# A change to a kernel

A Trainium2 kernel in raw Bass. Each change is traced through the code before it is run; then its result is given, and at the end why.

## The inputs

From the reference program:

~~~python
D_MODEL = 1024
BATCH = 1
SEQ = 1024
DEPTH = 1
MEM_LEN = 256
EPS = 1e-6
SB_HEADS = 16
SB_HEAD_DIM = 64
SB_WIDTH = SB_HEADS * SB_HEAD_DIM
SB_BLOCK = 128
SSD_EXPAND = 2
SSD_INNER = SSD_EXPAND * D_MODEL
SSD_HEAD_DIM = 64
SSD_HEADS = SSD_INNER // SSD_HEAD_DIM
SSD_GROUPS = 4
SSD_HEADS_PER_GROUP = SSD_HEADS // SSD_GROUPS
SSD_STATE = 128
SSD_CONV = 4
SSD_CHUNK = 128
SSD_CONV_DIM = SSD_INNER + 2 * SSD_GROUPS * SSD_STATE
MEM_HEADS = 4
MEM_HEAD_DIM = 256
MEM_WIDTH = MEM_HEADS * MEM_HEAD_DIM
N_BRANCHES = 3
D_FF = 4 * D_MODEL
IN_SIZES = (3 * SB_WIDTH, SSD_INNER, SSD_CONV_DIM, SSD_HEADS, MEM_WIDTH, N_BRANCHES * D_MODEL)
D_IN_PROJ = int(sum(IN_SIZES))
SPLIT_POINTS = tuple(int(v) for v in np.cumsum(IN_SIZES)[:-1])
kernel_name = "hybrid_gated_stickbreak_ssd_memxattn_block"
_drawn_inputs = setup_inputs
def setup_inputs(seed: int = 0) -> dict:
    key = jax.random.key(seed)
    ks = jax.random.split(key, 24)
    nrm = jax.random.normal
    f32 = jnp.float32
    def gain(k, n):
        return 1.0 + 0.05 * nrm(k, (DEPTH, n), f32)
    dt0 = jnp.exp(jax.random.uniform(ks[6], (DEPTH, SSD_HEADS), f32, minval=np.log(1e-3), maxval=np.log(1e-1)))
    dt_bias = dt0 + jnp.log(-jnp.expm1(-dt0))
    return {
        "x": nrm(ks[0], (BATCH, SEQ, D_MODEL), f32),
        "mem": nrm(ks[1], (BATCH, MEM_LEN, D_MODEL), f32),
        "norm_mix_pre": gain(ks[2], D_MODEL),
        "w_in": nrm(ks[3], (DEPTH, D_MODEL, D_IN_PROJ), f32) * D_MODEL ** -0.5,
        "conv_w": nrm(ks[4], (DEPTH, SSD_CONV, SSD_CONV_DIM), f32) * SSD_CONV ** -0.5,
        "conv_b": 0.02 * nrm(ks[5], (DEPTH, SSD_CONV_DIM), f32),
        "dt_bias": dt_bias,
        "a_log": jnp.log(jax.random.uniform(ks[7], (DEPTH, SSD_HEADS), f32, minval=1.0, maxval=16.0)),
        "d_skip": 1.0 + 0.1 * nrm(ks[8], (DEPTH, SSD_HEADS), f32),
        "ssd_norm": gain(ks[9], SSD_INNER),
        "norm_mem": gain(ks[10], D_MODEL),
        "w_mem_kv": nrm(ks[11], (DEPTH, D_MODEL, 2 * MEM_WIDTH), f32) * D_MODEL ** -0.5,
        "w_sb_out": nrm(ks[12], (DEPTH, SB_WIDTH, D_MODEL), f32) * SB_WIDTH ** -0.5,
        "w_ssd_out": nrm(ks[13], (DEPTH, SSD_INNER, D_MODEL), f32) * SSD_INNER ** -0.5,
        "w_mem_out": nrm(ks[14], (DEPTH, MEM_WIDTH, D_MODEL), f32) * MEM_WIDTH ** -0.5,
        "w_o": nrm(ks[15], (DEPTH, D_MODEL, D_MODEL), f32) * D_MODEL ** -0.5,
        "norm_mix_post": gain(ks[16], D_MODEL),
        "norm_mlp_pre": gain(ks[17], D_MODEL),
        "w_up": nrm(ks[18], (DEPTH, D_MODEL, D_FF), f32) * D_MODEL ** -0.5,
        "w_down": nrm(ks[19], (DEPTH, D_FF, D_MODEL), f32) * D_FF ** -0.5,
        "norm_mlp_post": gain(ks[20], D_MODEL),
    }
def setup_inputs(seed=0):
    import zlib
    import numpy as np
    out = dict(_drawn_inputs(seed))
    spreads = {}
    factors = {'conv_b': 16.615, 'norm_mem': 8.0, 'd_skip': 7.632, 'ssd_norm': 8.0}
    for name, (base, spread) in spreads.items():
        noise = np.random.default_rng([zlib.crc32(name.encode()), seed]).standard_normal(out[name].shape)
        drawn = base * np.exp(spread * noise) if base else spread * noise
        out[name] = __import__('jax').numpy.asarray(drawn.astype(out[name].dtype))
    for name, factor in factors.items():
        out[name] = (out[name] * factor).astype(out[name].dtype)
    return out
~~~

## The kernel

This version passes the check below. Parts that the changes do not touch are left out, as marked.

~~~python
from contextlib import ExitStack, contextmanager
from dataclasses import dataclass
from typing import Any
import concourse.bass as bass
from concourse import mybir
F32 = mybir.dt.float32
F32R = mybir.dt.float32r
ALU = mybir.AluOpType
ACT = mybir.ActivationFunctionType
AX_X = mybir.AxisListType.X
P = 128
D = 1024
KB = D // P
S = 1024
TB = S // P
HALF = 512
M = 256
MB = M // P
# ... lines 19 to 21 left out
GB = 4
MEM_HEADS = 4
MEM_SCALE = 256.0 ** -0.5
CONV = 4
# ... lines 26 to 69 left out
def norm_to_feature_major(nc, name, src, tokens, gain, xh, xl, consts):
    n_pairs = tokens // P // 2
    with stage(nc) as ctx:
        def sb(n, shape, dt=F32):
            return ctx.enter_context(nc.sbuf_tensor(f"{name}_{n}", shape, dt))
        def sem(n):
            return nc.alloc_semaphore(f"{name}_{n}")
# ... lines 77 to 91 left out
        def _(sp):
# ... lines 93 to 98 left out
        def _(act):
# ... lines 100 to 115 left out
        def _(dve):
# ... lines 117 to 140 left out
        def _(pe):
# ... lines 142 to 149 left out
class Ring:
    def __init__(self, nc, name, consts, raw, hi, lo):
        self.ones = consts["one"]
        self.raw, self.hi, self.lo = raw, hi, lo
        s = [nc.alloc_semaphore(f"{name}_{n}{i}") for n in ("loaded", "hi", "split", "used")
# ... lines 155 to 159 left out
def round_weights(nc, pool, ring, i, s):
    pool.wait_ge(ring.loaded[s], i * 16 + 16)
    pool.wait_ge(ring.used[s], i)
    nc.gpsimd.tensor_tensor(ring.hi[:, s].rearrange("p k n -> p (k n)"), ring.raw[:, s],
                            ring.ones[:].broadcast_to([P, D]), ALU.mult).then_inc(ring.hi_done[s], 1)
# ... lines 165 to 180 left out
def front(nc, ctx, a, proj, qk, kv, decay, table, dt_out, kept, xh, xl, consts):
    def sem(n):
        return nc.alloc_semaphore(f"fr_{n}")
    TILES, N_KV, Q = TB + MB, 2 * KB, KB // 2
# ... lines 185 to 188 left out
    BLOCK_PAIRS = [(b, b + 1) for b in (*range(2, Z0 + Z_EARLY, 2), *range(MQ0, G0, 2))]
# ... lines 190 to 192 left out
    FIRST_PAIR_ITEM = 2 + N_KV
    PRODUCTS = (1, 5, 2, 6, 7, 4, 3)
    T_ITEMS = (2, 5, 8, 11)
    def layout(stack, view, dt):
        def sb(n, shape, dt):
            return stack.enter_context(nc.sbuf_tensor(f"fr_{view}{n}", shape, dt))
        return {"t2": sb("t2", [P, 2, Q, HALF], dt), "t3": sb("t3", [P, 2, Q, HALF], dt), "t4": sb("t4", [P, 2, Q, HALF], dt),
                "w": sb("w", [P, RAW, D], F32), "fh": sb("fh", [P, SLOTS, D], F32R), "fl": sb("fl", [P, SLOTS, D], F32R),
                "back": sb("back", [P, 2 * BACK, HALF], dt), "sums": sb("sums", [P, 2, S], dt),
                "tiles": sb("tiles", [P, 4, S], dt), "hi": sb("hi", [P, 2, S], dt), "p1": sb("p1", [P, 2, HALF], F32)}
# ... lines 203 to 205 left out
    def small(n, shape, dt=F32):
        return ctx.enter_context(nc.sbuf_tensor(f"fr_{n}", shape, dt))
# ... lines 208 to 219 left out
    sigm = plain["hi"]
# ... lines 221 to 227 left out
    stats, gains, warm = small("stats", [P, 3, TILES]), small("gains", [P, 2, KB]), small("warm", [P, 1])
# ... lines 229 to 233 left out
    kv_tile = small("kvout", [P, 2, M])
    acc = ctx.enter_context(nc.psum_tensor("fr_ps", [P, 8, HALF], F32))
    def two_banks(b):
        return acc[:, b:b + 2].rearrange("p a n -> p (a n)")
    turned = [two_banks(4), two_banks(6)]
    ps_dtT = [acc[0:32, 3], acc[0:32, 6]]
# ... lines 240 to 246 stand in the diff
    squared, rooted, inverted, normed = sem("squared"), sem("rooted"), sem("inverted"), sem("normed")
    turned_done, gained, u_hi, u_split = sem("turned"), sem("gained"), sem("uhi"), sem("usplit")
    gains_loaded = sem("gains")
    w_loaded = [sem(f"wld{s}") for s in range(RAW)]
    first_rounded, first_w_split, first_used = sem("firstw"), sem("firstws"), sem("firstused")
    first_hi, first_lo, first_stored = sem("firsthi"), sem("firstlo"), sem("firstst")
    kv_hi, kv_split, kv_used, kv_out = (sem(n) for n in ("kvhi", "kvsplit", "kvused", "kvout"))
# ... lines 254 to 265 left out
        sem(n) for n in ("p1copied", "c11", "u2", "u3", "u4", "c22", "c21", "c12"))
# ... lines 267 to 302 left out
    def sync(sp, early_loads):
        def load_tile(i):
            if i >= 4:
                sp.wait_ge(normed, i - 3)
            src = a["x"][columns(i), :] if i < TB else a["mem"][columns(i - TB), :]
            sp.dma_start(x_tile[:, i % 4], src).then_inc(x_loaded[i % 4], 16)
        def load_item(n):
# ... lines 310 to 318 left out
            if n < 2:
                src = a["w_in"][n]
            elif n < FIRST_PAIR_ITEM:
                src = a["w_mem_kv"][n - 2]
            else:
                src = a["w_in"][BLOCK_PAIRS[(n - FIRST_PAIR_ITEM) // 2][n % 2]]
            sp.dma_start(raw_of(n), src).then_inc(w_loaded[n % RAW], 16)
        def store_kv(m):
            sp.wait_ge(kv_out, m + 1)
            sp.dma_start(kv[m], kv_tile[:, m % 2]).then_inc(kv_stored[m % 2], 16)
        def store_first():
            for b in range(2):
                sp.wait_ge(first_hi, b + 1)
                sp.dma_start(qk[0, b], hi_tiles[:, b].bitcast(F32)).then_inc(first_stored, 16)
                sp.wait_ge(first_lo, b + 1)
# ... lines 334 to 360 left out
        for dst, src in ((gains[:, 0], a["norm_mix_pre"]), (gains[:, 1], a["norm_mem"])):
# ... lines 362 to 369 left out
        for dst, src in ((wd, a["w_dt"]), (bias_row, a["dt_bias"].broadcast_to([P, 32])),
                         (a_row, a["a_log"].broadcast_to([P, 32]))):
# ... lines 372 to 397 left out
    def gpsimd(pool):
# ... lines 399 to 410 left out
        def weight_sums(c):
# ... lines 412 to 418 left out
            nc.gpsimd.tensor_tensor(sums[0], quarter_of(c, 1, 0), quarter_of(c, 1, 1), ALU.add).then_inc(summed_up, 1)
# ... lines 420 to 439 left out
        pool.wait_ge(u_split, TILES)
        nc.gpsimd.tensor_tensor(T2_raw, T3_raw, B11_raw, ALU.add).then_inc(t_far, 1)
# ... lines 442 to 445 left out
    def tensor(pe):
# ... lines 447 to 454 left out
        def piece(b, cols):
            half = cols.start // HALF
            out = acc[:, 2 * b + half, cols.start - half * HALF:cols.stop - half * HALF]
            for k in range(KB):
                for j, (l, r) in enumerate(split3((fh, xh), (fl, xl))):
                    last = nc.tensor.matmul(out, l[:, b, k * P:(k + 1) * P], r[:, k, cols],
                                            start=(k == 0 and j == 0), stop=(k == KB - 1 and j == 2))
            return last
        def pair_of(i):
# ... lines 464 to 474 stand in the diff
            for k in range(Q):
                for j, (l, r) in enumerate(split3(*zip(factor, moving))):
                    done = nc.tensor.matmul(bank(p, c), l[:, k * P:(k + 1) * P], r[:, k],
# ... lines 478 to 495 left out
            product(5, c, back_factor(S1), B12)
        def p2(c):
# ... lines 498 to 503 stand in the diff
            if c:
                pe.wait_ge(c11_made, c)
# ... lines 506 to 508 left out
        def p7(c):
            pe.wait_ge(back_split[S3], c + 1)
            if c:
# ... lines 512 to 518 stand in the diff
            if c:
                pe.wait_ge(u3_made, c)
            else:
# ... lines 522 to 530 left out
        def decays(h):
            for k in range(KB):
                for j, (l, r) in enumerate(split3((wdh, xh), (wdl, xl))):
# ... lines 534 to 538 left out
        for i in range(TB // 2):
            for n in range(2):
# ... lines 541 to 549 left out
                if 2 * i + n + 3 < TILES:
# ... lines 551 to 554 left out
        pe.wait_ge(gained, TILES)
        decays(1)
        pe.wait_ge(u_split, TILES)
        for m in range(N_KV):
            product_of_memory(m)
            if m == 3:
                pe.wait_ge(dtT_out, 2)
                pe.wait_ge(first_lo, 2)
# ... lines 563 to 585 left out
    def scalar(act):
# ... lines 587 to 600 left out
        def hi_of_first(b):
            act.wait_ge(first_used, b + 1)
            if b == 0:
                act.wait_ge(u_split, TILES)
                act.wait_ge(t_near, TB)
            nc.scalar.activation(hi_tiles[:, b], two_banks(2 * b), ACT.Copy).then_inc(first_hi, 1)
        def round_kv(m):
            n = m + 2
            act.wait_ge(w_loaded[n % RAW], loads_of(n))
            if m == 0:
                act.wait_ge(normed, TILES)
# ... lines 612 to 614 left out
                act.wait_ge(kv_used, m - 2)
            nc.scalar.activation(kv_slot(m)[0], raw_of(n), ACT.Copy).then_inc(kv_hi, 1)
        def evacuate_kv(m):
# ... lines 618 to 624 stand in the diff
                act.wait_ge(b12_stored, 32)
                act.wait_ge(dtT_done, 2)
            if n == 2:
# ... lines 628 to 633 left out
            out, src = {1: (B12[0], T1_raw), 2: (T2[0], T2_raw), 3: (T3[0], T3_raw), 4: (T4[0], T4_raw)}[n]
            nc.scalar.activation(out, src, ACT.Copy).then_inc(t_hi, 1)
# ... lines 636 to 644 left out
        def round_back(which, c):
# ... lines 646 to 652 left out
            elif which in (A22, S4):
                act.wait_ge(kv_used, N_KV)
# ... lines 655 to 675 left out
        def sigm_of_tile(c, row):
# ... lines 677 to 681 left out
            nc.scalar.activation(sigm[:, row], tiles[:, 2 * (c % 2) + row], ACT.Sigmoid).then_inc(tile_sigm, 1)
# ... lines 683 to 734 left out
    def vector(dve):
        def invert(i):
            dve.wait_ge(rooted, i + 1)
            nc.vector.reciprocal(stats[:, 2, i:i + 1], stats[:, 1, i:i + 1]).then_inc(inverted, 1)
            dve.wait_ge(inverted, i + 1)
            if i >= 2:
                dve.wait_ge(turned_done, i - 1)
            nc.vector.tensor_scalar(u[:, i % 2], x_tile[:, i % 4], stats[:, 2, i:i + 1], None,
                                    ALU.mult).then_inc(normed, 1)
        def scale_turned(i):
            dve.wait_ge(turned_done, i + 1)
            if i >= 2:
                dve.wait_ge(u_split, i - 1)
                dve.wait_ge(u_hi, i - 1)
                dve.wait_ge(raw_kept, 2 * min(i - 1, TB // 2))
            if TB // 2 <= i - 2 < TB:
                dve.wait_ge(t_near, 2 * (i - 1 - TB // 2))
            which = 0 if i < TB else 1
            nc.vector.tensor_tensor(by_block(scaled[:, i % 2]), by_block(turned[i % 2]),
                                    gains[:, which][:, :, None].broadcast_to([P, KB, P]), ALU.mult).then_inc(gained, 1)
        def rest_of_u(i):
            dve.wait_ge(u_hi, i + 1)
            hi, lo = halves_of(i)
            nc.vector.tensor_tensor(lo, by_block(scaled[:, i % 2]), hi.bitcast(F32), ALU.subtract).then_inc(u_split, 1)
        def lo_of_first(b):
            dve.wait_ge(first_hi, b + 1)
            if b == 0:
                dve.wait_ge(turned_done, TILES)
            nc.vector.tensor_tensor(first_low[:, b], two_banks(2 * b), hi_tiles[:, b].bitcast(F32),
                                    ALU.subtract).then_inc(first_lo, 1)
# ... lines 765 to 773 left out
        def rest_of_t(n):
# ... lines 775 to 777 left out
            pair, src = {1: (B12, T1_raw), 2: (T2, T2_raw), 3: (T3, T3_raw), 4: (T4, T4_raw)}[n]
            nc.vector.tensor_tensor(pair[1], src, pair[0].bitcast(F32), ALU.subtract).then_inc(t_split, 1)
# ... lines 780 to 793 left out
        def c11(c):
# ... lines 795 to 797 left out
            if c == 0:
                dve.wait_ge(kv_used, N_KV)
            nc.vector.tensor_tensor(quarter_out(c, 0, FIRST_COLS), bank(2, c), p1_kept[:, c % 2], ALU.add).then_inc(c11_made, 1)
        def make_u2(c):
            dve.wait_ge(p_done[6], c + 1)
            nc.vector.tensor_tensor(quarter_out(c, 0, LAST_COLS), bank(6, c), p1_kept[:, c % 2], ALU.add).then_inc(u2_made, 1)
        def make_u3(c):
# ... lines 805 to 807 left out
            nc.vector.tensor_tensor(quarter_out(c, 1, FIRST_COLS), bank(7, c), quarter_out(c, 0, LAST_COLS),
                                    ALU.add).then_inc(u3_made, 1)
        def make_u4(c):
            dve.wait_ge(u3_made, c + 1)
            x = quarter_out(c, 0, LAST_COLS)
            nc.vector.tensor_tensor(x, bank(5, c), x, ALU.add).then_inc(u4_made, 1)
        def c22(c):
            nc.vector.tensor_tensor(quarter_out(c, 1, LAST_COLS), bank(5, c), quarter_out(c, 1, FIRST_COLS),
                                    ALU.add).then_inc(c22_made, 1)
# ... lines 817 to 821 left out
        def c12(c):
# ... lines 823 to 825 left out
            nc.vector.tensor_tensor(x, bank(3, c), x, ALU.add).then_inc(c12_made, 1)
# ... lines 827 to 830 left out
                                    ALU.subtract).then_inc(tile_lo, 1)
        def gate_of_tile(c, row):
            dve.wait_ge(tile_sigm, gates_to(c, row))
# ... lines 834 to 852 stand in the diff
        rest_of_kv(0)
        rest_of_kv(1)
        rest_of_kv(2)
# ... lines 856 to 858 left out
        for m in range(N_KV):
            if m + 3 < N_KV:
# ... lines 861 to 863 left out
            if m == 5:
                dve.wait_ge(small_loaded, 48)
                dve.wait_ge(dt_done, 1)
                nc.vector.tensor_tensor(dt_raw[:], ps_dt, bias_row[:, None, :].broadcast_to([P, TB, 32]),
                                        ALU.add).then_inc(dt_dve, 1)
                dve.wait_ge(dt_dve, 1)
                nc.vector.tensor_scalar(capped[:], dt_raw[:], 40.0, None, ALU.min).then_inc(dt_dve, 1)
            if m == 7:
                dve.wait_ge(dt_act, 3)
                nc.vector.tensor_tensor(dt_out[:], soft[:], dt_raw[:], ALU.max).then_inc(dt_dve, 1)
                nc.vector.tensor_scalar(a_row[:], a_row[:], -1.0, None, ALU.mult).then_inc(dt_dve, 1)
                dve.wait_ge(dt_dve, 4)
                nc.vector.tensor_tensor(da_out[:], dt_out[:], a_row[:, None, :].broadcast_to([P, TB, 32]),
                                        ALU.mult).then_inc(dt_dve, 1)
# ... lines 878 to 920 left out
    def load_kept(sp):
        sp.wait_ge(p_done[5], PAIRS)
        for part, x in enumerate(B12):
# ... lines 924 to 940 left out
def stick_breaking(nc, ctx, before, w_in, conv_w, conv_b, proj, qk, y, uh, ul, consts):
    def sb(n, shape, dt=F32):
        return ctx.enter_context(nc.sbuf_tensor(f"sb_{n}", shape, dt))
    def sem(n):
# ... lines 945 to 954 stand in the diff
    ident_r, hidden_r = sb("identr", [P, P], F32R), sb("hiddenr", [P, P], F32R)
    n_conv = MQ0 - X0
    cw, cb = sb("cw", [P, n_conv, CONV]), sb("cb", [P, n_conv])
    ps_z = ctx.enter_context(nc.psum_tensor("sb_psz", [P, S], F32))
# ... lines 959 to 962 left out
    scores, beta_done, keep_done, scanned, weighted = (
        sem(n) for n in ("scores", "beta", "keep", "scanned", "weighted"))
# ... lines 965 to 968 left out
    ps_g = ctx.enter_context(nc.psum_tensor("sb_psg", [P, 2, HALF], F32))
    small_loaded, zeroed = sem("small"), sem("zeroed")
    half_done = sem("halfdone")
    drained = [sem(f"drained{h}") for h in range(2)]
    z_sigm = [sem(f"zsigm{h}") for h in range(2)]
# ... lines 974 to 984 stand in the diff
    AT_STEP = (5, 7, 9, 11, 13, 15, 17, 19)
    fill_from = [0]
    for i in range(N):
        fill_from.append(fill_from[-1] + AT_STEP[i % TB])
    event_of = [i for i in range(N) for _ in range(AT_STEP[i % TB])]
    units, at_event, upto = [], [], []
    for i in range(EVENTS):
        here = []
        if i < N and i % STEPS in (V_AT, V_AT + 1):
            here += [("v", i // STEPS, 4 * (i % STEPS - V_AT), 4)]
        n = i - LAG
# ... lines 996 to 1001 left out
    def kind_of(m):
        return kinds[m % PER]
    def begins(m):
        return event_of[m * 2 * PASSES]
    def ends(m, h):
        return event_of[m * 2 * PASSES + h * PASSES + PASSES - 1]
    def gates_before(m):
# ... lines 1009 to 1014 stand in the diff
    def row_of(m):
        return X0 + convs_before(m) if kind_of(m) == "x" else Z0 + Z_EARLY + gates_before(m)
    def load_q(sp, p, a):
        rows = slice(64 * a, 64 * a + 64)
        for half in range(2):
            to = slice(64 * half, 64 * half + 64)
            sp.dma_start(q_both[to, a].bitcast(F32), qk[half, p + Q0, rows]).then_inc(qk_loaded[a], 16)
    def load_k(sp, p, a):
        rows = slice(64 * a, 64 * a + 64)
        for half in range(2):
            to = slice(64 * half, 64 * half + 64)
            for part in range(2):
                sp.dma_start(k_twice[a][to, part].bitcast(F32), qk[part, p + K0, rows]).then_inc(qk_loaded[a], 16)
    def load_v(sp, p):
        signal, count = before.stored_at(V0 + p)
        sp.wait_ge(signal, count)
        sp.dma_start(v_raw[:], proj[V0 + p]).then_inc(v_loaded, 16)
    def load(sp, m):
# ... lines 1033 to 1035 left out
        sp.dma_start(ring.raw[:, s], w_in[row_of(m)]).then_inc(ring.loaded[s], 16)
    def early_loads(sp):
# ... lines 1038 to 1041 left out
        for dst, src in ((cw, conv_w), (cb, conv_b)):
            sp.dma_start(dst[:], src).then_inc(small_loaded, 16)
# ... lines 1044 to 1054 left out
    def sync(sp):
        def store(m):
            if kind_of(m) == "x":
                sp.wait_ge(silu_done, convs_before(m) + 1)
# ... lines 1059 to 1071 stand in the diff
                if at == V_AT + 2:
                    sp.wait_ge(turned, at_event[p * STEPS + V_AT + 1][0] + 1)
                    load_v(sp, p + 1)
# ... lines 1075 to 1080 left out
                load_q(sp, p, 1)
                load_k(sp, p, 1)
            if at == Y_LAG + 1 and p >= 1:
# ... lines 1084 to 1091 stand in the diff
    def tensor(pe):
        def turn(u):
            kind, n, j0, cnt = units[u]
            if kind == "v" and u == at_event[n * STEPS + V_AT][0]:
# ... lines 1096 to 1100 left out
                pe.wait_ge(lo_done, u - 1)
            for j in range(j0, j0 + cnt):
                if kind == "v":
# ... lines 1104 to 1110 stand in the diff
            for x in range(first, min(end, FILL * 2 * PASSES)):
                m, h, k, j = x // (2 * PASSES), x // PASSES % 2, x % PASSES // 3, x % 3
                s = m % 2
# ... lines 1114 to 1124 left out
                last = nc.tensor.matmul(ps_g[:, h], l[:, s, k], r[:, k, h * HALF:(h + 1) * HALF],
# ... lines 1126 to 1128 left out
        def score(i):
# ... lines 1130 to 1139 left out
            first = S - cols
            for c in range(0, cols, HALF):
                e = min(cols, c + HALF)
                for part in range(2):
                    if c == 0 and part:
                        nc.tensor.matmul(ps_z[:, 0:P], ident_r[:], hidden_r[:], start=False, stop=False)
                    last = nc.tensor.matmul(ps_z[:, c:e], q_both[:, a, t * P:(t + 1) * P],
# ... lines 1147 to 1149 left out
        def weigh_values(n):
            G, a, t = n // 4, n // TB % 2, n % TB
            pe.wait_ge(lo_done, upto[n + LAG])
# ... lines 1153 to 1156 left out
            for j in range(t + 1):
                lo_col = max(0, j - (t - 3)) * P
                at = TB - 1 - j
                for part, w in enumerate((wth, wtl)):
                    last = nc.tensor.matmul(ps_y[:, lo_col:], v_both[:, a, at].rearrange("p h d -> p (h d)"),
# ... lines 1162 to 1164 left out
        for i in range(EVENTS):
# ... lines 1166 to 1171 left out
            if i >= Y_LAG and (i - Y_LAG) % 4 == 3:
                weigh_values(i - Y_LAG)
            if 0 < i < N:
                project(fill_from[i], middle)
            if LAG <= i < N + LAG:
                pe.wait_ge(weighted, i - LAG + 1)
# ... lines 1178 to 1181 left out
    def moved(u, dst, part):
        kind, n, j0, cnt = units[u]
        if kind == "v":
            ps = ps_t[:, u % 2, 0:cnt * P].rearrange("p (j a d) -> p a j d", j=cnt, a=2)
            return v_both[:, :, j0:j0 + cnt, part], ps
# ... lines 1187 to 1189 left out
    def scalar(act):
        def hi(u):
            kind, n, j0, _ = units[u]
            act.wait_ge(turned, u + 1)
            if kind == "v" and n and u == at_event[n * STEPS + V_AT][0]:
                act.wait_ge(y_done, n * 4)
            if kind == "w" and n >= 4 and n % 4 == 0 and j0 == TB - 1 - n % TB:
                act.wait_ge(y_done, n // 4)
            if kind == "w" and n == 0:
                for signal, count in before.outs:
                    act.wait_ge(signal, count)
            out, src = moved(u, wth, 0)
            nc.scalar.activation(out, src, ACT.Copy).then_inc(hi_done, 1)
        def evacuate(m, h):
            s, cols, kind = m % 2, slice(h * HALF, (h + 1) * HALF), kind_of(m)
            if h:
# ... lines 1206 to 1228 stand in the diff
            n = convs_before(m)
# ... lines 1230 to 1236 stand in the diff
                cols = (i % TB + 1) * P
                act.wait_ge(scores, i + 1)
                if i >= 3:
# ... lines 1240 to 1253 stand in the diff
                    if ends(m, h) == i:
                        evacuate(m, h)
                if kind_of(m) == "x" and ends(m, 1) == i:
                    first_tap(m)
            if i >= Y_LAG and (i - Y_LAG) % 4 == 3:
                G = (i - Y_LAG) // 4
# ... lines 1260 to 1264 left out
                nc.scalar.activation(y_tile[rows, (g % 2) * HALF:(g % 2 + 1) * HALF], ps_y[64:128],
                                     ACT.Copy).then_inc(y_upper, 1)
    def gpsimd(pool):
        def round_block(m):
# ... lines 1269 to 1275 left out
            nc.gpsimd.tensor_tensor(ring.hi[:, s].rearrange("p k n -> p (k n)"), ring.raw[:, s],
                                    ring.ones[:].broadcast_to([P, D]), ALU.mult).then_inc(ring.hi_done[s], 1)
        def rest_of_block(m):
            s, flat = m % 2, "p k n -> p (k n)"
            pool.wait_ge(ring.hi_done[s], m // 2 + 1)
            if m < 2:
# ... lines 1282 to 1297 stand in the diff
                if i == max(0, begins(m) - 2) + 1:
# ... lines 1299 to 1305 stand in the diff
            dve.wait_ge(hi_done, u + 1)
# ... lines 1307 to 1326 stand in the diff
            rows = slice(64 * (g // 2), 64 * (g // 2) + 64)
            dve.wait_ge(y_done, G + 1)
            dve.wait_ge(y_upper, G + 1)
            half = y_tile[rows, (g % 2) * HALF:(g % 2 + 1) * HALF]
            nc.vector.tensor_tensor(half, ps_y[0:64], half, ALU.add).then_inc(y_out, 1)
# ... lines 1332 to 1336 left out
        nc.vector.memset(rest[:, :, 0:1], 1.0).then_inc(ones_set, 1)
        nc.vector.memset(padded[:, :, 0:CONV - 1], 0.0).then_inc(zeroed, 1)
        dve.wait_ge(ones_set, 1)
        dve.wait_ge(small_loaded, 32)
        for i in range(EVENTS):
            if i < N:
                cols = (i % TB + 1) * P
                dve.wait_ge(keep_done, i + 1)
                kept = rest[:, i % 3, 1:cols + 1]
                nc.vector.tensor_tensor_scan(kept, kept, kept, 1.0, ALU.mult, ALU.bypass).then_inc(scanned, 1)
            for u in at_event[i]:
# ... lines 1348 to 1357 stand in the diff
            if i >= Y_LAG and (i - Y_LAG) % 4 == 3:
                add_halves((i - Y_LAG) // 4)
    return Programs(sync, gpsimd, tensor, scalar, vector), early_loads
def ssd(nc, w_in, w_out, proj, y, squares, decay, table, dt, d_rows, uh, ul, plain_ul, ps_first, consts):
    with stage(nc) as ctx:
        def sb(n, shape, dt_=F32):
            return ctx.enter_context(nc.sbuf_tensor(f"ssd_{n}", shape, dt_))
        def ps(n, shape):
            return ctx.enter_context(nc.psum_tensor(f"ssd_{n}", shape, F32))
        def sem(n):
            return nc.alloc_semaphore(f"ssd_{n}")
        R = HPG
        N = GROUPS * TB
        ring = Ring(nc, "sg", consts, sb("gw", [P, 2, D]), sb("gwh", [P, 2, KB, P], F32R), sb("gwl", [P, 2, KB, P], F32R))
        out_tile = sb("out", [P, 2, S])
# ... lines 1373 to 1386 left out
        ps_g = ps_first[:, 0].rearrange("p (h n) -> p h n", h=2)
# ... lines 1388 to 1405 left out
        g_stored = [sem(f"gstored{s}") for s in range(2)]
# ... lines 1407 to 1413 left out
        def ends(m, h):
            return (m * 2 * PASSES + h * PASSES + PASSES - 1) // SLOT
# ... lines 1416 to 1429 left out
        def _(sp):
            def load_bc(n):
                g, c = n // TB, n % TB
                for i, b in enumerate((B0, C0)):
                    sp.dma_start(bcT[:, n % 2, i], proj[b + g][:, c * P:(c + 1) * P]).then_inc(bc_loaded[n % 2], 16)
            def load_x(n):
                g, c = n // TB, n % TB
                src = proj[X0 + g * GB:X0 + (g + 1) * GB].rearrange("k p n -> p k n")[:, :, c * P:(c + 1) * P]
                sp.dma_start(xT[:, n % 2], src).then_inc(x_loaded[n % 2], 16)
            def load_z(n):
                g, c = n // TB, n % TB
                src = proj[Z0 + g * GB:Z0 + (g + 1) * GB].rearrange("k p n -> p k n")[:, :, c * P:(c + 1) * P]
                if n >= 2:
                    sp.wait_ge(y_done, n - 1)
                sp.dma_start(zT[:, n % 2], src).then_inc(z_loaded[n % 2], 16)
            def load_a(n):
                src = decay[0, n:n + 1].broadcast_to([P, R, P])
                sp.dma_start(a_row[:, n % 2], src).then_inc(a_loaded[n % 2], 16)
            def load_e(n):
                for half in range(2):
                    src = decay[1, n:n + 1].rearrange("a (q h) l -> a q h l", h=2)[:, :, half]
# ... lines 1451 to 1533 left out
        def _(pe):
# ... lines 1535 to 1628 left out
        def _(act):
# ... lines 1630 to 1724 left out
        def _(pool):
# ... lines 1726 to 1785 left out
        def _(dve):
# ... lines 1787 to 1867 left out
def merge_branches(nc, ctx, w_out, proj, kv, y, squares, ssd_gain, merged, yh, yl, plain_yl, ps, first_wh, first_wl, consts):
    gates_of = (0, 1, 1, 2)
    PARTS, PART = 4, 2 * KB
    N, SLOTS = PARTS * KB, PARTS * 2 * KB
    RAW, W_RAW, W_KEPT = 5, 2, 3
    DB = 2
    UNITS, STEPS, PERIOD, MA0 = 2 * MEM_HEADS, 4, 5, 5
    STAT_AT = (7, 9, 20, 24)
    def sb(n, shape, dt=F32):
        return ctx.enter_context(nc.sbuf_tensor(f"mg_{n}", shape, dt))
    def sem(n):
        return nc.alloc_semaphore(f"mg_{n}")
    def ps_(n, shape):
        return ctx.enter_context(nc.psum_tensor(f"mg_{n}", shape, F32))
# ... lines 1882 to 1889 left out
    y_tile = sb("y", [P, HALF])
# ... lines 1891 to 1901 left out
    multiplied, summed = sem("mult"), sem("summed")
    gain_loaded, ssq_loaded, g_summed, g_rooted, g_inverted = (
        sem(n) for n in ("gain", "ssqld", "gsum", "groot", "ginv"))
    q_loaded, q_hi, q_split, k_loaded, k_hi, k_split = (
        sem(n) for n in ("qld", "qhi", "qsplit", "kld", "khi", "ksplit"))
    v_loaded, v_turned, v_hi, v_split = (sem(n) for n in ("vld", "vturned", "vhi", "vsplit"))
    scores, topped, lessened, e_done, inverted, prob_done = (
        sem(n) for n in ("scores", "topped", "less", "e", "inverted", "prob"))
# ... lines 1910 to 1934 left out
    def sync(sp, early):
# ... lines 1936 to 1957 left out
        def load_q(u):
            h, half = u // 2, u % 2
            if u:
                sp.wait_ge(q_split, u)
            src = proj[MQ0 + h * DB:MQ0 + (h + 1) * DB].rearrange("k p n -> p k n")[:, :, half * HALF:(half + 1) * HALF]
# ... lines 1963 to 1971 left out
        def store_memory(u, d):
            h, half = u // 2, u % 2
# ... lines 1974 to 2010 left out
    def gpsimd(pool):
# ... lines 2012 to 2021 left out
        def add(n):
# ... lines 2023 to 2316 left out
def mix_and_mlp(nc, ctx, merge, merged, w_o, x, mix_gain, mlp_gain, w_up, w_down, closing_gain, h, f_kept, dst, consts):
    def sem(n):
        return nc.alloc_semaphore(f"ff_{n}")
    T_SLOTS, RAW = 3, 3
    N_UP, PAIRS, Q = FF_CHUNKS * KB, FF_CHUNKS * KB // 2, KB // 2
# ... lines 2322 to 2333 left out
    def layout(stack, view, dt):
        def sb(n, shape, dt):
            return stack.enter_context(nc.sbuf_tensor(f"ff_{view}{n}", shape, dt))
# ... lines 2337 to 2340 left out
        sb("end", [P, 32], F32)
# ... lines 2342 to 2372 left out
    acc = ctx.enter_context(nc.psum_tensor("ff_ps", [P, 4, D], F32))
# ... lines 2374 to 2399 left out
        sem(n) for n in ("mixed", "msummed", "mrooted", "minverted", "mscaled", "hadded", "hst"))
# ... lines 2401 to 2404 left out
        sem(n) for n in ("t1made", "t1hi", "t1split", "t2made", "t2hi", "t2split"))
# ... lines 2406 to 2411 left out
        sem(n) for n in ("p1copied", "u2", "u3", "u4", "c22", "c21", "c12"))
# ... lines 2413 to 2416 left out
        sem(n) for n in ("dnhi", "dnsplit", "fhi", "fsplit", "blockused", "partdone"))
# ... lines 2418 to 2421 left out
        sem(n) for n in ("summed", "rooted", "inverted", "scaled", "finished", "lastadded", "stored"))
# ... lines 2423 to 2438 left out
    def chain(c):
        half = c // KB
# ... lines 2441 to 2544 left out
        for dst_, src in ((gain, mix_gain), (gains[:], mlp_gain)):
# ... lines 2546 to 3061 left out
    def vector(dve):
# ... lines 3063 to 3081 left out
        def scale_turned(t):
            dve.wait_ge(turned_done, t + 1)
            if t and t < TB - 1:
                dve.wait_ge(v_split, t)
            if 0 < t <= TB // 2:
                dve.wait_ge(b11_kept, t)
                dve.wait_ge(b21_kept, t)
            if TB // 2 < t < TB - 1:
                dve.wait_ge(t2_made, t - TB // 2)
                dve.wait_ge(t3_made, t - TB // 2)
            nc.vector.tensor_tensor(v_of(t), by_block(turned),
                                    gains[:, :, None].broadcast_to([P, KB, P]), ALU.mult).then_inc(gained, 1)
# ... lines 3094 to 3243 left out
        def invert(t):
            dve.wait_ge(rooted, t + 1)
            nc.vector.reciprocal(stats[:, 2, t:t + 1], stats[:, 1, t:t + 1]).then_inc(inverted, 1)
            dve.wait_ge(inverted, t + 1)
# ... lines 3248 to 3372 left out
def set_constants(nc, consts):
    with stage(nc) as ctx:
# ... lines 3375 to 3377 left out
        def _(pool):
# ... lines 3379 to 3388 left out
def layer(nc, a, out, scratch):
    proj, qk, y, kv, h = (scratch[n] for n in ("proj", "qk", "y", "kv", "h"))
    decay, table, squares = scratch["decay"], scratch["table"], scratch["squares"]
    with ExitStack() as ctx:
        def sb(c, n, shape, dt=F32):
            return c.enter_context(nc.sbuf_tensor(n, shape, dt))
# ... lines 3395 to 3402 left out
        with ExitStack() as c:
            xh, xl = sb(c, "uh", [P, KB, S], F32R), sb(c, "ul", [P, KB, S], F32R)
            with stage(nc) as begin:
# ... lines 3406 to 3411 left out
                def _(sp):
# ... lines 3413 to 3415 left out
                def _(pool):
# ... lines 3417 to 3419 left out
                def _(pe):
# ... lines 3421 to 3423 left out
                def _(act):
# ... lines 3425 to 3427 left out
                def _(dve):
                    first.vector(dve)
                    stick.vector(dve)
            ps_first = c.enter_context(nc.psum_tensor("first_ps", [P, 2, S], F32))
            first_weights = ssd(nc, a["w_in"], a["w_branch"], proj, y, squares, decay, table, dt, a["d_skip"], xh, xl,
                                plain_ul, ps_first, consts)
        with stage(nc) as rest:
            with ExitStack() as c:
# ... lines 3436 to 3438 left out
                c.enter_context(nc.psum_tensor("kept_ps", [P, 2, S], F32))
# ... lines 3440 to 3445 left out
            def _(sp):
# ... lines 3447 to 3449 left out
            def _(pool):
# ... lines 3451 to 3453 left out
            def _(pe):
# ... lines 3455 to 3457 left out
            def _(act):
# ... lines 3459 to 3461 left out
            def _(dve):
# ... lines 3463 to 3490 left out
def kernel(**inputs):
# ... lines 3492 to 3499 left out
    scratch = {n: nc.dram_tensor(f"scratch_{n}", shape, F32, kind=KIND).ap()
# ... lines 3501 to 3506 left out
~~~

## The check

Each version is built for the chip and then run in the instruction-level simulator with its race detector on. The run must end, and the outputs must be finite and agree with the reference within bounds. A version can fail by a data race, a semaphore race, a deadlock, NaN or inf, wrong values, a read of memory that it has not written, or a refusal by the build. The simulator fills memory that was never written with NaN and refuses most reads of bytes that still belong to an earlier tile. The race detector takes semaphore waits and drains, with what follows from them, as order. Queue order serves between TensorE's matmuls and transposes, except in the row-tile case below; on another engine it does not order a compute instruction's write after an earlier compute instruction's read, whatever the distance. It also counts as data races, when nothing orders them, two engines on one PSUM bank and 32-partition quadrant, reads included; two matmuls from different row tiles of one tiling mode into one bank and quadrant; and two Pool instructions in which different Q7 cores both read or both write the same 16 partitions, the cores being counted from each operand's start partition. A wait on an engine's compute instruction covers its earlier compute instructions. Most reads of SBUF or PSUM bytes last written under another tensor's name are refused, padding included.

## Change 1, to the kernel above

~~~diff
--- before.py
+++ after.py
@@ -240,7 +240,7 @@
     ps_dt = acc[:, 0, 0:TB * 32].rearrange("p (t c) -> p t c", t=TB)
     ps_cs = acc[:, 1].rearrange("p (a n) -> p a n", a=2)
     ps_csT = acc[0:32, 6:8].rearrange("p a n -> p (a n)")
-    ps_kv = [acc[:, b, 0:M] for b in (4, 5)]
+    ps_kv = [acc[:, b, 0:M] for b in (4, 5, 2)]
     def bank(p, c):
         return acc[:, (len(PRODUCTS) * c + PRODUCTS.index(p)) % 8]
     x_loaded = [sem(f"xld{s}") for s in range(4)]
@@ -464,11 +464,13 @@
             return slice(i * 2 * P, (i + 1) * 2 * P)
         def product_of_memory(m):
             pe.wait_ge(kv_split, m + 1)
-            if m >= 2:
-                pe.wait_ge(kv_out, m - 1)
+            if m >= len(ps_kv):
+                pe.wait_ge(kv_out, m - len(ps_kv) + 1)
+            if m == 2:
+                pe.wait_ge(first_lo, 2)
             for k in range(KB):
                 for j, (l, r) in enumerate(split3((kv_slot(m)[0], memh), (kv_slot(m)[1], meml))):
-                    last = nc.tensor.matmul(ps_kv[m % 2], l[:, k * P:(k + 1) * P], r[:, k],
+                    last = nc.tensor.matmul(ps_kv[m % len(ps_kv)], l[:, k * P:(k + 1) * P], r[:, k],
                                             start=(k == 0 and j == 0), stop=(k == KB - 1 and j == 2))
             last.then_inc(kv_used, 1)
         def product(p, c, factor, moving):
@@ -498,6 +500,8 @@
             if c:
                 pe.wait_ge(c22_made, c)
                 pe.wait_ge(u4_made, c)
+            else:
+                pe.wait_ge(kv_out, N_KV)
             product(2, c, front_factor(c, 1), B21)
         def p6(c):
             pe.wait_ge(back_split[S2], c + 1)
@@ -512,7 +516,6 @@
                 pe.wait_ge(u2_made, c)
             else:
                 pe.wait_ge(t_split, 3)
-                pe.wait_ge(kv_out, N_KV)
             product(7, c, back_factor(S3), T3)
         def p4(c):
             pe.wait_ge(back_split[A22], c + 1)
@@ -618,7 +621,7 @@
             act.wait_ge(kv_used, m + 1)
             if m >= 2:
                 act.wait_ge(kv_stored[m % 2], 16 * (m // 2))
-            nc.scalar.activation(kv_tile[:, m % 2], ps_kv[m % 2], ACT.Copy).then_inc(kv_out, 1)
+            nc.scalar.activation(kv_tile[:, m % 2], ps_kv[m % len(ps_kv)], ACT.Copy).then_inc(kv_out, 1)
         def round_t(n):
             if n == 1:
                 act.wait_ge(t_near, TB)
@@ -834,19 +837,20 @@
             x = tiles[:, 2 * (c % 2) + row]
             nc.vector.tensor_tensor(x, x, sigm[:, row], ALU.mult).then_inc(gated, 1)
         dve.wait_ge(gains_loaded, 32)
+        for i in range(3):
+            invert(i)
+            if i:
+                scale_turned(i - 1)
         for i in range(2):
-            invert(i)
-        scale_turned(0)
-        for i in range(1, TILES):
-            if i == 1:
-                rest_of_u(0)
-                scale_turned(1)
-                rest_of_u(1)
-                invert(2)
-            else:
-                scale_turned(i)
-                if i + 1 < TILES:
-                    invert(i + 1)
+            rest_of_u(i)
+        invert(3)
+        for i in range(2, TILES):
+            scale_turned(i)
+            if i == 2:
+                rest_of_u(i)
+            if i + 2 < TILES:
+                invert(i + 2)
+            if i > 2:
                 rest_of_u(i)
             if i == TB - 3:
                 take_decays(0)
@@ -945,10 +949,11 @@
         return nc.alloc_semaphore(f"sb_{n}")
     KV_BLOCKS = 2 * KB
     w_lo, wtl = sb("wl", [P, 2, KB, P], F32R), sb("wtl", [P, TB, HALF], F32R)
-    v_both, out_tile = sb("v", [P, 2, TB, 2, 64], F32R), sb("out", [P, 2, S])
+    v_both = sb("v", [P, 2, TB, 2, 64], F32R)
+    y_tile, _ = sb("y", [P, S]), sb("gap", [P, S])
     v_raw, sigm = sb("vraw", [P, S]), sb("sigm", [P, S])
     q_both, k_twice = sb("q", [P, 2, S], F32R), [sb(f"k{a}", [P, 2, S], F32R) for a in range(2)]
-    y_tile, beta, _ = sb("y", [P, S]), sb("beta", [P, 3, S]), sb("gap", [P, 3, S])
+    beta, out_tile = sb("beta", [P, 4, S]), sb("out", [P, 3, S])
     w_hi, wth, w_raw = sb("wh", [P, 2, KB, P], F32R), sb("wth", [P, TB, HALF], F32R), sb("w", [P, 2, D])
     ring = Ring(nc, "sb", consts, w_raw, w_hi, w_lo)
     rest, padded = sb("rest", [P, 3, S + 1]), sb("padded", [P, 2, CONV - 1 + S])
@@ -974,11 +979,11 @@
     multiplied = [sem(f"multiplied{h}") for h in range(2)]
     TAPS, tapped = CONV - 1, sem("tapped")
     conv_step, sigm_done, silu_done = sem("convstep"), sem("sigm"), sem("silu")
-    g_stored = [sem(f"gstored{s}") for s in range(2)]
+    g_stored = [sem(f"gstored{s}") for s in range(3)]
     STEPS = 2 * TB
     N = SB_PAIRS * STEPS
-    LAG, Y_LAG = 2, 3
-    V_AT = 4
+    LAG, Y_LAG = 3, 4
+    V_AT = 5
     EVENTS = N + Y_LAG
     FILL = SB_PAIRS * PER
     PASSES = KB * 3
@@ -1009,6 +1014,10 @@
         return sum(kind_of(x) == "z" for x in range(m))
     def convs_before(m):
         return m - gates_before(m)
+    def tile_at(m):
+        return 2 if kind_of(m) == "z" else convs_before(m) % 2
+    def uses_before(m):
+        return gates_before(m) if kind_of(m) == "z" else convs_before(m) // 2
     def freed(h, m):
         by_dve = gates_before(m)
         return (drained[h], m - by_dve), (multiplied[h], by_dve)
@@ -1059,13 +1068,13 @@
             else:
                 sp.wait_ge(multiplied[0], gates_before(m) + 1)
                 sp.wait_ge(multiplied[1], gates_before(m) + 1)
-            sp.dma_start(proj[row_of(m)], out_tile[:, m % 2]).then_inc(g_stored[m % 2], 16)
+            sp.dma_start(proj[row_of(m)], out_tile[:, tile_at(m)]).then_inc(g_stored[tile_at(m)], 16)
         for i in range(EVENTS + 4):
             for m in range(2, FILL):
                 if i == max(0, begins(m) - 5):
                     load(sp, m)
             for m in range(FILL):
-                if i == ends(m, 1) + {"x": 5, "z": 2}[kind_of(m)]:
+                if i == ends(m, 1) + {"x": 6, "z": 2}[kind_of(m)]:
                     store(m)
             p, at = i // STEPS, i % STEPS
             if p + 1 < SB_PAIRS:
@@ -1084,8 +1093,9 @@
                 sp.wait_ge(y_out, p * 4)
                 sp.dma_start(y[Y_SB + p - 1], y_tile[:]).then_inc(stored, 16)
         sp.wait_ge(stored, 16 * SB_PAIRS)
+        for s, n in enumerate((convs_before(FILL) // 2, convs_before(FILL) // 2, gates_before(FILL))):
+            sp.wait_ge(g_stored[s], 16 * n)
         for s in range(2):
-            sp.wait_ge(g_stored[s], 16 * FILL // 2)
             sp.wait_ge(before.kv_stored[s], 16 * KV_BLOCKS // 2)
         for signal, count in before.outs:
             sp.wait_ge(signal, count)
@@ -1104,7 +1114,7 @@
                     src = v_raw[:, j * P:(j + 1) * P]
                 else:
                     c = j - (TB - 1 - n % TB)
-                    src = beta[:, n % 3, c * P:(c + 1) * P]
+                    src = beta[:, n % 4, c * P:(c + 1) * P]
                 last = nc.tensor.transpose(ps_t[:, u % 2, (j - j0) * P:(j - j0 + 1) * P], src, consts["ident"][:])
             last.then_inc(turned, 1)
         def project(first, end):
@@ -1206,23 +1216,23 @@
                 act.wait_ge(ring.used[s], m // 2 + 1)
             else:
                 act.wait_ge(half_done, m + 1)
-                if kind == "z" and m >= 2:
-                    act.wait_ge(g_stored[s], (m // 2) * 16)
+                if kind == "z" and uses_before(m):
+                    act.wait_ge(g_stored[2], uses_before(m) * 16)
                 if kind == "x" and convs_before(m) >= 2:
                     act.wait_ge(conv_step, (convs_before(m) - 1) * TAPS)
             if kind == "x":
                 nc.scalar.activation(padded[:, convs_before(m) % 2, CONV - 1 + h * HALF:CONV - 1 + (h + 1) * HALF],
                                      ps_g[:, h], ACT.Copy).then_inc(drained[h], 1)
             else:
-                nc.scalar.activation(out_tile[:, s, cols], ps_g[:, h], ACT.Sigmoid).then_inc(z_sigm[h], 1)
+                nc.scalar.activation(out_tile[:, 2, cols], ps_g[:, h], ACT.Sigmoid).then_inc(z_sigm[h], 1)
         def first_tap(m):
-            n, s = convs_before(m), m % 2
+            n, s = convs_before(m), tile_at(m)
             act.wait_ge(drained[0], n + 1)
             act.wait_ge(drained[1], n + 1)
             if n == 0:
                 act.wait_ge(small_loaded, 32)
-            if m >= 2:
-                act.wait_ge(g_stored[s], (m // 2) * 16)
+            if uses_before(m):
+                act.wait_ge(g_stored[s], uses_before(m) * 16)
             nc.scalar.activation(out_tile[:, s], padded[:, n % 2, 0:S], ACT.Identity, scale=cw[:, n, 0:1],
                                  bias=cb[:, n:n + 1]).then_inc(tapped, 1)
         def sigmoid_of_conv(m):
@@ -1230,7 +1240,7 @@
             act.wait_ge(conv_step, (n + 1) * TAPS)
             if n:
                 act.wait_ge(silu_done, n)
-            nc.scalar.activation(sigm[:], out_tile[:, m % 2], ACT.Sigmoid).then_inc(sigm_done, 1)
+            nc.scalar.activation(sigm[:], out_tile[:, tile_at(m)], ACT.Sigmoid).then_inc(sigm_done, 1)
         act.wait_ge(zeroed, 1)
         for i in range(EVENTS):
             if i < N:
@@ -1240,14 +1250,14 @@
                     act.wait_ge(weighted, i - 2)
                 nc.scalar.activation(rest[:, i % 3, 1:cols + 1], ps_z[:, 0:cols], ACT.Sigmoid,
                                      scale=-0.125).then_inc(keep_done, 1)
-                if i >= 3:
+                if i >= 4:
                     act.wait_ge(turned, upto[i - 1])
-                nc.scalar.activation(beta[:, i % 3, 0:cols], ps_z[:, 0:cols], ACT.Sigmoid,
+                nc.scalar.activation(beta[:, i % 4, 0:cols], ps_z[:, 0:cols], ACT.Sigmoid,
                                      scale=0.125).then_inc(beta_done, 1)
             for u in at_event[i]:
                 hi(u)
             for m in range(FILL):
-                if kind_of(m) == "x" and i == ends(m, 1) + 3:
+                if kind_of(m) == "x" and i == min(ends(m, 1) + 4, EVENTS - 1):
                     sigmoid_of_conv(m)
             for m in range(FILL):
                 for h in range(2):
@@ -1282,16 +1292,10 @@
                 pool.wait_ge(before.p_done[6], before.pairs)
             nc.gpsimd.tensor_tensor(ring.lo[:, s].rearrange(flat), ring.raw[:, s],
                                     ring.hi[:, s].rearrange(flat).bitcast(F32), ALU.subtract).then_inc(ring.split[s], 1)
-        def silu(m):
-            pool.wait_ge(sigm_done, convs_before(m) + 1)
-            nc.gpsimd.tensor_tensor(out_tile[:, m % 2], out_tile[:, m % 2], sigm[:], ALU.mult).then_inc(silu_done, 1)
         round_block(0)
         rest_of_block(0)
         for i in range(N):
             cols = (i % TB + 1) * P
-            for m in range(FILL):
-                if kind_of(m) == "x" and i == min(ends(m, 1) + 4, N - 1):
-                    silu(m)
             for m in range(1, FILL):
                 if i == max(0, begins(m) - 2):
                     round_block(m)
@@ -1299,7 +1303,7 @@
                     rest_of_block(m)
             pool.wait_ge(scanned, i + 1)
             pool.wait_ge(beta_done, i + 1)
-            nc.gpsimd.tensor_tensor(beta[:, i % 3, 0:cols], beta[:, i % 3, 0:cols], rest[:, i % 3, 0:cols],
+            nc.gpsimd.tensor_tensor(beta[:, i % 4, 0:cols], beta[:, i % 4, 0:cols], rest[:, i % 3, 0:cols],
                                     ALU.mult).then_inc(weighted, 1)
     def vector(dve):
         def lo(u):
@@ -1307,20 +1311,22 @@
             out, src = moved(u, wtl, 1)
             hi = moved(u, wth, 0)[0].bitcast(F32)
             nc.vector.tensor_tensor(out, src, hi, ALU.subtract).then_inc(lo_done, 1)
-        def convolve(m, taps):
-            n, s = convs_before(m), m % 2
-            for tap in taps:
-                if tap == 1:
-                    dve.wait_ge(tapped, n + 1)
-                else:
-                    dve.wait_ge(conv_step, n * TAPS + tap - 1)
-                nc.vector.scalar_tensor_tensor(
-                    out_tile[:, s], padded[:, n % 2, tap:tap + S], cw[:, n, tap:tap + 1],
-                    out_tile[:, s], ALU.mult, ALU.add).then_inc(conv_step, 1)
+        def convolve(m, tap):
+            n, s = convs_before(m), tile_at(m)
+            if tap == 1:
+                dve.wait_ge(tapped, n + 1)
+            else:
+                dve.wait_ge(conv_step, n * TAPS + tap - 1)
+            nc.vector.scalar_tensor_tensor(
+                out_tile[:, s], padded[:, n % 2, tap:tap + S], cw[:, n, tap:tap + 1],
+                out_tile[:, s], ALU.mult, ALU.add).then_inc(conv_step, 1)
+        def silu(m):
+            dve.wait_ge(sigm_done, convs_before(m) + 1)
+            nc.vector.tensor_tensor(out_tile[:, tile_at(m)], out_tile[:, tile_at(m)], sigm[:], ALU.mult).then_inc(silu_done, 1)
         def silu_of_gate(m, h):
             cols = slice(h * HALF, (h + 1) * HALF)
             dve.wait_ge(z_sigm[h], gates_before(m) + 1)
-            nc.vector.tensor_tensor(out_tile[:, m % 2, cols], ps_g[:, h], out_tile[:, m % 2, cols],
+            nc.vector.tensor_tensor(out_tile[:, 2, cols], ps_g[:, h], out_tile[:, 2, cols],
                                     ALU.mult).then_inc(multiplied[h], 1)
         def add_halves(G):
             g = G % 4
@@ -1348,10 +1354,11 @@
                 lo(u)
             for m in range(FILL):
                 end = ends(m, 1)
-                if kind_of(m) == "x" and i == end + 1:
-                    convolve(m, range(1, 2))
-                if kind_of(m) == "x" and i == end + 2:
-                    convolve(m, range(2, CONV))
+                for tap in range(1, CONV):
+                    if kind_of(m) == "x" and i == min(end + max(tap, 1), EVENTS - 1):
+                        convolve(m, tap)
+                if kind_of(m) == "x" and i == min(end + 5, EVENTS - 1):
+                    silu(m)
                 for h in range(2):
                     if kind_of(m) == "z" and i == ends(m, h):
                         silu_of_gate(m, h)
~~~

### Trace

1. Hunks in diff order.
- `ps_kv` gains bank 2, three accumulators in place of two.
- `product_of_memory` waits `kv_out` by `len(ps_kv)`, and m == 2 waits `first_lo` 2.
- `p2(0)` gains `kv_out, N_KV`, and `p7(0)` loses it.
- `evacuate_kv` indexes modulo 3.
- Front DVE prologue: `invert` runs two tiles ahead.
- Stick-breaking buffers: `beta` 4 slots, `out_tile` 3 slots, `y_tile` and `gap` moved.
- `g_stored` becomes three semaphores. LAG 3, Y_LAG 4, V_AT 5.
- `tile_at` and `uses_before` drive the store, evacuation, taps and sigmoid.
- `silu` moves from Pool to DVE. Taps run one per event. Store of an x block moves to end+6, sigmoid to end+4.

2. Bank 2 at its start. `piece(1, …)` writes banks 2 and 3. They are read by `hi_of_first(1)` and `lo_of_first(1)`. Product m=2 is the first to write bank 2 and waits `first_lo` 2. DVE reached that through `first_hi`, so both readers are finished. m=3 reuses bank 4 after `kv_out` 1; m=15 uses bank 4 after `kv_out` 13, which covers m=12. `ps_dt` is bank 0, `ps_cs` bank 1, `ps_dtT` banks 3 and 6, `ps_csT` banks 6 and 7: none meets bank 2.

3. Can the earlier `first_lo` wait deadlock? PE used to wait before m=3 with three products issued, and now waits with two. DVE issues `rest_of_kv(0..2)`, then three unprinted lines, then the loop with m+3. A `lo_of_first` placed behind something needing `kv_used` 3 would close a cycle. The placement is left out; nothing printed shows such a cycle.

4. Bank 2 at its end. `bank(p, 0)` gives 1→0, 5→1, 2→2, 6→3, 7→4, 4→5. The lowest bank of `ps_kv` is met by p2(0), which now waits `kv_out` 16. Banks 4 and 5 are met by p7 and p4, later in `PRODUCTS` order, and the PE stream has already waited. The call order itself is left out. The removed wait is therefore covered by the new one if the calls follow `PRODUCTS`.

5. Front DVE order: invert 0, 1, scale 0, invert 2, scale 1, rest 0, rest 1, invert 3, scale 2, rest 2, invert 4, scale 3, invert 5, rest 3. `invert(i+2)` waits `turned_done` i+1, the value `scale_turned(i)` has just waited for, so slot `u[:, i % 2]` is free. `scale_turned(2)` needs `u_split` 1 and `scale_turned(4)` needs 3; both are already issued. `x_tile` slot (i+2)%4 is loaded after `normed` i-1, reached earlier. Last trip i=7 runs invert(9), the tenth tile; every tile 0..9 is inverted once.

6. Does ACT supply `rooted` i+3 before it needs `gained` i+2? `invert(2)` now precedes `scale_turned(1)`. An ACT order with hi(1) before root(2) would deadlock. That order is in left-out lines, so this remains a risk without a finding.

7. SBUF positions in units of S words. Before: wl 0-2, wtl 2-6, v 6-8, out 8-10, vraw, sigm, q 12-14, k 14-18, y 18, beta 19-22, gap 22-25, wh at 25. After: y 8, gap 9, beta 18-22, out 22-25, wh at 25. The total is 9S for the rearranged ones both ways; other tensors do not move.

8. These bytes may overlap the front's tensors. `beta[:, 0]` now takes position 18 at event 0, ahead of the `before.outs` wait. ACT first waits `scores` 1, an increment from a PE instruction behind all front products, which orders factor reads. Exactly which front tensor sits at 18 depends on left-out sizes. `out_tile` at 22-25 is first written by ACT at event 3 at the earliest (half 0 of block 0 ends with pass 23, and event 3 holds passes 21 to 31). In event 3 the loop runs `hi` for w n=0 first, which waits all `before.outs`; LAG 3 just meets this. `y_tile` is first written at event 7.

9. Beta ring. Slot i%4 was last read by the turn of n=i-4, at event i-1. ACT waits `turned, upto[i - 1]` for i ≥ 4. For i=4 that includes the w unit of n=0 at event 3. `rest` keeps three slots and waits `weighted` i-2, covering i-3. PE at event i-1 needs only `weighted` i-3, so no cycle.

10. Values and weights. `weigh_values` runs at i=7, 11, …, and at i=N+3, the last event, for n=N-1. It waits `upto[n + LAG]`, events through i-1. v units at 5 and 6 precede the weigh at 7. For pair n, `hi` waits `y_done` 4n, produced at event 16n+3, before 16n+5. For w, `y_done` n//4 comes from the weigh at n+3, issued before the turn in the same event. `load_v` at 7 waits for the v unit of event 6.

11. Convolution timing. Cumulative fill 0, 5, 12, 21, 32, 45, 60, 77, 96 makes blocks end at 8q+5 and 8q+7. Even taps fall at 8q+6, 7, 8 and odd taps at 8q+8, 9, 10; at 8q+8 the m loop emits even tap 3 before odd tap 1, so `conv_step` order matches n*3+tap. Sigmoid is at 8q+9 and 8q+11, silu at 8q+10 and 8q+12. The second sigmoid waits `silu_done` n, issued on DVE at 8q+10, which does not need ACT's event 8q+11. `sigm` is therefore never overwritten early.

12. Tail. If a conv block ends at N-1, its taps fall at N, N+1, N+2, and its sigmoid and silu at N+3=EVENTS-1. ACT reaches that sigmoid from DVE taps already issued, DVE then reaches silu. The store at N+5 lies in `range(EVENTS + 4)`.

13. Does `silu` on DVE have its order? Tap 3 precedes the ACT sigmoid through `conv_step`, and `sigm_done` carries both to silu. All operands are SBUF tensors starting at partition 0, so no quadrant mismatch as the Trainium skill describes it. Pool loses only the `sigm_done` wait; its block work uses its own ring waits.

14. Store slots. Conv n uses slot n%2 and waits 16*(n//2), exactly its earlier uses. The previous store of a slot is issued at SP event end-2 or earlier and needs no later ACT event. The gate slot 2 waits 16*gates before. `n_conv` convs split evenly if their count is even; the final waits take `convs_before(FILL) // 2` per slot and the gate count. Only one store per semaphore is in flight, since a slot's next writer waits first. The `padded` wait (n-1)*3 is met two blocks earlier.

15. Weighing. No printed line fails. The riskiest new access is the m=2 matmul into bank 2, closed by `pe.wait_ge(first_lo, 2)`; the early DVE `invert` depends on unseen ACT order, and position 18 on unseen sizes. A failure would most likely be a deadlock from steps 3 or 6, ahead of a race at step 8. The forecast is a pass.

Verdict before the run: it passes the check (chance of passing: 77 in 100).

### Result

The version passed the check. It also gave the right result on a Trainium2 chip.

## Why change 1 passed

A near version failed with a data race:

~~~text
PsumBankConflict: PSUM bank conflict (core 0): PE WRITE(fr_ps) and the earlier Activation READ(fr_ps) both use PSUM bank 4, partitions 0-31, and nothing orders them: the earlier instruction is Activation instruction #47 and engine PE is only synchronized with Activation instructions through #44.
Prior Instruction I-8087 : ACT Activation wait:S[fr_kvused]>=1 out=[dt.float32@fr_kvout_set:[[512, 128], [1, 256]]] in=[dt.float32@fr_ps_set+2048:[[4096, 128], [1, 256]], 0, 1, 0] func=ActivationFunctionType.Copy  update:S[fr_kvout]++1
[cut]
~~~

From that version to this one:

~~~diff
--- before.py
+++ after.py
@@ -241,5 +241,5 @@
     ps_cs = acc[:, 1].rearrange("p (a n) -> p a n", a=2)
     ps_csT = acc[0:32, 6:8].rearrange("p a n -> p (a n)")
-    ps_kv = [acc[:, b, half * M:(half + 1) * M] for half in range(2) for b in (4, 5)]
+    ps_kv = [acc[:, b, 0:M] for b in (4, 5, 2)]
     def bank(p, c):
         return acc[:, (len(PRODUCTS) * c + PRODUCTS.index(p)) % 8]
@@ -467,4 +467,6 @@
             if m >= len(ps_kv):
                 pe.wait_ge(kv_out, m - len(ps_kv) + 1)
+            if m == 2:
+                pe.wait_ge(first_lo, 2)
             for k in range(KB):
                 for j, (l, r) in enumerate(split3((kv_slot(m)[0], memh), (kv_slot(m)[1], meml))):
@@ -499,4 +501,6 @@
                 pe.wait_ge(c22_made, c)
                 pe.wait_ge(u4_made, c)
+            else:
+                pe.wait_ge(kv_out, N_KV)
             product(2, c, front_factor(c, 1), B21)
         def p6(c):
@@ -513,5 +517,4 @@
             else:
                 pe.wait_ge(t_split, 3)
-                pe.wait_ge(kv_out, N_KV)
             product(7, c, back_factor(S3), T3)
         def p4(c):
~~~

The skill pages and the checker share one rule: two engines must not use one PSUM bank and quadrant at once, whatever the columns.

In the near version `half * M:(half + 1) * M` over banks 4 and 5 gave four accumulators in two banks. Product m = 2 would take the upper half of bank 4, but its only `kv_out` wait began at m = 4. The message shows ACT reading `fr_ps_set+2048`, which is bank 4, after `fr_kvused` >= 1. That is the evacuation of m = 0. The PE instruction is not printed; it is likely the matmul of m = 2.

Here `ps_kv = [acc[:, b, 0:M] for b in (4, 5, 2)]` gives each accumulator a bank of its own. The m = 3 product returns to bank 4 only after `kv_out` reaches 1, through `m - len(ps_kv) + 1`.

Bank 2 has two guards here. It held part of `two_banks(2)`, which ACT and DVE read for block 1, so m = 2 waits `first_lo` 2. Product 2 at c = 0 writes `bank(2, 0)`, also bank 2, so `p2(0)` now waits `kv_out` 16. That wait was moved from `p7(0)`, whose bank is 4. No run removes either guard alone.

The trace in hindsight. The forecast was right. Steps 2 and 4 decided it: `first_lo` 2 before m = 2, `kv_out` 1 before m = 3, `kv_out` 16 before `p2(0)`.

Step 3 is false in "used to wait before m=3 with three products issued": that wait follows `product_of_memory(m)` at m == 3, so four had been issued; now two have.

Step 5 is false in "Last trip i=7": the last trip is i = 9, and i = 7 is the last that inverts.

Steps 3, 6 and 8 left doubts on unprinted order and sizes, and step 4 on call order; the pass shows no deadlock or race there. Steps 12 and 14 rest on left-out block kinds and counts.

To carry over. When PSUM accumulators are added for more overlap, check that each has its own bank or that waits order the engines' accesses, since column halves of one bank and quadrant still conflict between engines when nothing orders them. For a borrowed bank, check a wait on its last readers before the first write, and on the last evacuation before its next owner writes.
